# A change to a kernel

A Trainium2 kernel in Tile for eight cores. Each change is traced through the code before it is run; then its result is given, and at the end why.

## The inputs

From the reference program:

~~~python
D_MODEL = 1024
BATCH = 1
SEQ = 512
DEPTH = 2
N_MEM = 256
CONV_CH = D_MODEL // 2
CONV_WIDTH = 31
DIFF_HEADS = 4
DIFF_HEAD_DIM = 64
DIFF_V_DIM = 2 * DIFF_HEAD_DIM
DIFF_QK = DIFF_HEADS * 2 * DIFF_HEAD_DIM
DIFF_WIDTH = DIFF_HEADS * DIFF_V_DIM
IN_COLS = 2 * CONV_CH + 2 * DIFF_QK + DIFF_WIDTH
Q_BLOCK = 128
REL_BUCKETS = 32
REL_MAX_DIST = 128
RWKV_HEAD_DIM = 64
RWKV_HEADS = D_MODEL // RWKV_HEAD_DIM
DECAY_LORA = 64
ICLR_LORA = 64
GATE_LORA = 160
GN_EPS = 64e-5
XATTN_HEADS = 4
XATTN_HEAD_DIM = D_MODEL // XATTN_HEADS
FFN_HIDDEN = 4 * D_MODEL
N_EVEN = (DEPTH + 1) // 2
N_ODD = DEPTH // 2
NORM_EPS = 1e-6
kernel_name = 'hybrid_conv_diffattn_rwkv7_encoder'
~~~

The reference program's inputs, by name, type and shape, before any split over the cores:

~~~text
x: bfloat16 [1, 512, 1024]
mem: bfloat16 [1, 256, 1024]
rel_bias_table: bfloat16 [32, 4]
norm_mix: bfloat16 [2, 1024]
norm_xattn: bfloat16 [2, 1024]
norm_mem: bfloat16 [2, 1024]
norm_ffn: bfloat16 [2, 1024]
norm_final: bfloat16 [1024]
ab_w_in: bfloat16 [1, 1024, 2560]
ab_w_out: bfloat16 [1, 1024, 1024]
conv_w: bfloat16 [1, 31, 512]
conv_b: bfloat16 [1, 512]
conv_ln_g: bfloat16 [1, 512]
conv_ln_b: bfloat16 [1, 512]
diff_lq1: bfloat16 [1, 64]
diff_lk1: bfloat16 [1, 64]
diff_lq2: bfloat16 [1, 64]
diff_lk2: bfloat16 [1, 64]
diff_subln_g: bfloat16 [1, 128]
rwkv_mu: bfloat16 [1, 6, 1024]
rwkv_w_r: bfloat16 [1, 1024, 1024]
rwkv_w_k: bfloat16 [1, 1024, 1024]
rwkv_w_v: bfloat16 [1, 1024, 1024]
rwkv_w_o: bfloat16 [1, 1024, 1024]
rwkv_w0: bfloat16 [1, 2, 1024]
rwkv_w1: bfloat16 [1, 2, 1024, 64]
rwkv_w2: bfloat16 [1, 2, 64, 1024]
rwkv_a0: bfloat16 [1, 2, 1024]
rwkv_a1: bfloat16 [1, 2, 1024, 64]
rwkv_a2: bfloat16 [1, 2, 64, 1024]
rwkv_g1: bfloat16 [1, 1024, 160]
rwkv_g2: bfloat16 [1, 160, 1024]
rwkv_k_k: bfloat16 [1, 1024]
rwkv_k_a: bfloat16 [1, 1024]
rwkv_r_k: bfloat16 [1, 16, 64]
rwkv_ln_g: bfloat16 [1, 1024]
rwkv_ln_b: bfloat16 [1, 1024]
xattn_w_q: bfloat16 [2, 1024, 1024]
xattn_w_kv: bfloat16 [2, 1024, 2048]
xattn_w_o: bfloat16 [2, 1024, 1024]
ffn_w_up: bfloat16 [2, 1024, 4096]
ffn_w_down: bfloat16 [2, 4096, 1024]
~~~

## The kernel

This version passes the check below. Parts that the changes do not touch are left out, as marked.

~~~python
import math
from contextlib import ExitStack
import numpy as np
import concourse.bass as bass
from concourse import mybir
from concourse.kernels.custom_comms import mesh
ALL = ("core_a", "core_b", "hbm")
HEAD = ("core_a", "core_b")
RG = [list(range(8))]
BF = mybir.dt.bfloat16
F16 = mybir.dt.float16
F32 = mybir.dt.float32
ACT = mybir.ActivationFunctionType
OP = mybir.AluOpType
# ... lines 15 to 17 left out
def input_shard_spec():
    return {
        "rel_bias_table": (None, HEAD),
        "conv_w": (None, None, ALL),
        "conv_b": (None, ALL),
# ... lines 23 to 49 left out
def kernel(tc, ins, outs):
    nc = tc.nc
    V, S, G, T, SP = nc.vector, nc.scalar, nc.gpsimd, nc.tensor, nc.sync
# ... lines 53 to 62 left out
    fdram = nc.dram_tensor("relvec", [1, 1024], BF)
    dbgn = []
    def dbg(name, ap):
        if DBG is None:
            return
        d = nc.dram_tensor("dbg_" + name, list(ap.shape), ap.dtype)
        SP.dma_start(out=d[:], in_=ap)
        DBG.append("dbg_" + name)
    def after(dma, inst):
        if inst is not None:
# ... lines 73 to 78 left out
    with (
        tc.sbuf_pool(name="const", bufs=1) as cp,
        tc.sbuf_pool(name="wt", bufs=1) as wp,
        tc.sbuf_pool(name="act", bufs=1) as ap_,
        tc.sbuf_pool(name="tmp", bufs=1) as tp,
        tc.psum_pool(name="ps", bufs=8) as pp,
    ):
        st = ExitStack()
        l0 = st.enter_context(tc.sbuf_pool(name="l0", bufs=1))
        S.preload_act_table_set("natural_log_exp_and_others")
        pid = SP.partition_id()
        pidA = S.partition_id()
        def ps(dtype=F32, name="mm"):
            return pp.tile([128, 512 if dtype == F32 else 1024], dtype, name=name, tag="mm")
# ... lines 93 to 105 stand in the diff
            out=win[:, :, 4:6, :].rearrange("p k a c -> p k (a c)"),
# ... lines 107 to 131 stand in the diff
                SP.dma_start(
# ... lines 133 to 144 stand in the diff
        ones = cp.tile([128, 128], BF, name="ones")
        V.memset(ones[:], 1.0)
        cst = cp.tile([128, 8], F32, name="cst")
        V.memset(cst[:, 0:1], 1e-6)
        V.memset(cst[:, 1:2], 1e-5)
        V.memset(cst[:, 2:3], 64e-5 * RS * RS)
        eps6, eps5, epsg = cst[:, 0:1], cst[:, 1:2], cst[:, 2:3]
        flip = cp.tile([128, 128], BF, name="flip")
        G.memset(flip[:], 1.0)
        G.affine_select(out=flip[:], in_=flip[:], pattern=[[1, 128]], compare_op=OP.is_equal, fill=0.0, base=-127, channel_multiplier=1)
        identh = cp.tile([128, 128], F16, name="identh")
        V.tensor_copy(identh[:], ident[:])
        ident2 = cp.tile([128, 64], BF, name="ident2")
        V.tensor_tensor(out=ident2[:], in0=ident[:, 0:64], in1=ident[:, 64:128], op=OP.add)
        zero = cp.tile([128, 128], BF, name="zero")
        V.memset(zero[:], 0.0)
        gv0 = cp.tile([128, 16], F32, name="gv0")
        gv = cp.tile([128, 128], F32, name="gv")
        gv2 = cp.tile([128, 64], F32, name="gv2")
        t0 = ps(BF)
        T.transpose(t0[:, 0:16], bank0[:], ident[0:16, 0:16])
        V.tensor_copy(gv0[:], t0[:, 0:16])
        def rms(h, goff, name, g=gv):
            sq = tp.tile([128, 8, 64], BF, name="sq")
            S.activation(sq[:], h[:], ACT.Square)
            hg = tp.tile([128, 8, 64], F32, name="hg")
            V.tensor_tensor(out=hg[:], in0=h[:], in1=g[:, goff : goff + 8].unsqueeze(2).to_broadcast([128, 8, 64]), op=OP.mult)
            ss = ps()
            for k in range(8):
                T.matmul(ss[:, 0:64], ones[:], sq[:, k, :], start=(k == 0), stop=(k == 7))
            rs = tp.tile([128, 64], F32, name="rs")
            S.activation(rs[:], ss[:, 0:64], ACT.Ln, scale=1.0 / 1024, bias=eps6)
            S.activation(rs[:], rs[:], ACT.Exp, scale=-0.5)
            hn = tp.tile([128, 8, 64], F16, name="hn")
            V.tensor_tensor(out=hn[:], in0=hg[:], in1=rs[:].unsqueeze(1).to_broadcast([128, 8, 64]), op=OP.mult)
            return hn
        def gather_h(hn, name):
            hall = ap_.tile([128, 8, 512], F16, name="hall", tag="hall")
            mesh.tile_mesh_allgather_device(tc, hall[:], hn[:].rearrange("p k t -> p (k t)"), "R p f -> S p R f", replica_groups=RG)
            return hall[:].rearrange("p r (k t) -> p r k t", k=8)
        def load_big(src, name, inst):
            w = wp.tile([128, 8, 1024], BF, name=name, tag="wbig", bufs=3)
            sv = src.rearrange("(k p) c -> p k c", p=128)
            for q in range(2):
                after(SP.dma_start(out=w[:, 4 * q : 4 * q + 4, :], in_=sv[:, 4 * q : 4 * q + 4, :]), inst)
            return w
        def big(w, *acts):
            o = ps()
            n = 8 * len(acts)
            for d in range(8):
                for i, (a, k) in enumerate((a, k) for a in acts for k in range(8)):
                    T.matmul(o[:, d * 64 : d * 64 + 64], w[:, k, d * 128 : d * 128 + 128], a[:, k, :], start=(i == 0), stop=(i == n - 1))
            return o
        XT = wp.tile([128, 8, 512], BF, name="XT", tag="u8", bufs=3)
        xsq = wp.tile([128, 8, 512], BF, name="xsq", tag="u8", bufs=3)
        for t in range(4):
            t0 = ps(BF)
# ... lines 202 to 284 stand in the diff
            s_ = s4[t]
            mx = l0.tile([128, 1], F32, name="mx", bufs=2)
            V.reduce_max(out=mx[:], in_=s_[:], axis=AX.X)
            V.tensor_scalar(out=mx[:], in0=mx[:], scalar1=-1.0, scalar2=None, op0=OP.mult)
            p_ = l0.tile([128, 512], F16, name="p_", bufs=3)
            sm = l0.tile([128, 1], F32, name="sm", bufs=2)
            S.activation(p_[:], s_[:], ACT.Exp, bias=mx[:], accum_out=sm[:])
# ... lines 292 to 310 stand in the diff
            ev = S.copy if t % 2 else V.tensor_copy
            ev(pT[:, :, t * 128 : t * 128 + 128], tt[:, 0:512].rearrange("p (j q) -> p j q", j=4))
        po = ps()
        for t in range(4):
# ... lines 315 to 321 stand in the diff
        lam_init = 0.8 - 0.6 * math.exp(0.0)
        lp = l0.tile([128, 2], BF, name="lp", bufs=1)
        V.memset(lp[:], 0.0)
        V.tensor_tensor(out=lp[0:64, 0:1], in0=gv2[0:64, 43:44], in1=gv2[0:64, 44:45], op=OP.mult)
        V.tensor_tensor(out=lp[64:128, 1:2], in0=gv2[64:128, 43:44], in1=gv2[64:128, 44:45], op=OP.mult)
        t0 = ps()
        T.matmul(t0[:, 0:2], ones[:], lp[:], start=True, stop=True)
        le = l0.tile([128, 2], F32, name="le", bufs=1)
        S.activation(le[:], t0[:, 0:2], ACT.Exp)
        nlam = cp.tile([128, 1], F32, name="nlam")
        V.tensor_tensor(out=nlam[:], in0=le[:, 1:2], in1=le[:, 0:1], op=OP.subtract)
        V.tensor_scalar(out=nlam[:], in0=nlam[:], scalar1=-lam_init, scalar2=None, op0=OP.add)
        subg = cp.tile([128, 1], F32, name="subg")
        V.tensor_scalar(out=subg[:], in0=gv2[:, 9:10], scalar1=1.0 - lam_init, scalar2=None, op0=OP.mult)
        hres = ap_.tile([128, 8, 64], F32, name="hres", tag="hres", bufs=2)
        t0 = ps(BF)
# ... lines 338 to 378 stand in the diff
        T.matmul(oo[:], zero[:], XT[:, 0, :], start=True, stop=False)
        def out_half(ks):
            for d in range(8):
                for a in (mhi, mlo):
# ... lines 383 to 440 stand in the diff
        dq = l0.tile([128, 256], BF, name="dq", bufs=1)
        S.activation(dq[:], dv[:].rearrange("p h t -> p (h t)"), ACT.Square)
        t0 = ps()
        T.matmul(t0[:, 0:256], ones[:], dq[:], start=True, stop=True)
        dr = l0.tile([128, 256], F32, name="dr", bufs=1)
        S.activation(dr[:], t0[:, 0:256], ACT.Ln, scale=1.0 / 128, bias=eps6)
        S.activation(dr[:], dr[:], ACT.Exp, scale=-0.5)
        V.scalar_tensor_tensor(
            out=mixf[:, 4:8, :], in0=dv[:], scalar=subg[:], in1=dr[:].rearrange("p (h t) -> p h t", h=4), op0=OP.mult, op1=OP.mult
        )
        S.copy(mhi[:, 4:8, :], mixf[:, 4:8, :])
        V.tensor_tensor(out=mlo[:, 4:8, :], in0=mixf[:, 4:8, :], in1=mhi[:, 4:8, :], op=OP.subtract)
        wq = load_big(ins["xattn_w_q"][0], "wq0", c_i)
        wo = load_big(ins["xattn_w_o"][0], "wo0", or_i)
        def load_ffn(l, inst):
            wu = wp.tile([128, 8, 512], BF, name="wup")
            after(SP.dma_start(out=wu[:], in_=ins["ffn_w_up"][l].rearrange("(k p) c -> p k c", p=128)), inst)
            wd = wp.tile([128, 4, 1024], BF, name="wdn")
            after(SP.dma_start(out=wd[:], in_=ins["ffn_w_down"][l].rearrange("(k p) c -> p k c", p=128)), inst)
            wup.append(wu)
            wdn.append(wd)
        wup, wdn = [], []
        load_ffn(0, or_i)
        def residual(o, h):
            h2 = ap_.tile([128, 8, 64], F32, name="hres", tag="hres", bufs=2)
            V.tensor_tensor(out=h2[:], in0=o[:].rearrange("p (k t) -> p k t", k=8), in1=h[:], op=OP.add)
            return h2
        def xattn(l, h, wq, wo):
            hg = tp.tile([128, 8, 64], F32, name="hg")
            V.tensor_tensor(out=hg[:], in0=h[:], in1=gv[:, 16 + 8 * l : 24 + 8 * l].unsqueeze(2).to_broadcast([128, 8, 64]), op=OP.mult)
            hi = tp.tile([128, 8, 64], F16, name="hi")
            S.copy(hi[:], hg[:])
            lo = tp.tile([128, 8, 64], F16, name="lo")
            V.tensor_tensor(out=lo[:], in0=hg[:], in1=hi[:], op=OP.subtract)
            sq = tp.tile([128, 8, 64], BF, name="sq")
            S.activation(sq[:], h[:], ACT.Square)
            q_ = big(wq, hi, lo)
            ss = ps()
            for e in range(2):
                for k in range(8):
                    T.matmul(ss[64 * e : 64 * e + 64, 0:1], sq[:, k, :], ones[:, 0:1], start=(k == 0), stop=(k == 7))
            rs = tp.tile([128, 2], F32, name="rsc")
            S.activation(rs[:, 0:1], ss[:, 0:1], ACT.Ln, scale=1.0 / 1024, bias=eps6)
            S.activation(rs[:, 0:1], rs[:, 0:1], ACT.Exp, scale=-0.5)
            V.tensor_scalar(out=rs[:, 1:2], in0=rs[:, 0:1], scalar1=-1.0, scalar2=None, op0=OP.mult)
            qx = tp.tile([128, 8, 64], F16, name="qx")
            S.activation(qx[:].rearrange("p k t -> p (k t)"), q_[:], ACT.Copy, scale=1.0 / 16)
            ql = tp.tile([128, 8, 64], F16, name="ql")
            V.scalar_tensor_tensor(out=ql[:].rearrange("p k t -> p (k t)"), in0=q_[:], scalar=1.0 / 16, in1=qx[:].rearrange("p k t -> p (k t)"), op0=OP.mult, op1=OP.subtract)
            kva = KV[l]
            s_ = ps()
            for h_ in range(4):
                o_ = s_[64 * (h_ // 2) : 64 * (h_ // 2) + 64, 256 * (h_ % 2) : 256 * (h_ % 2) + 256]
                kts = (2 * h_, 2 * h_ + 1)
                prods = [(qx[:, t, :], kva[:, t, 0:256]) for t in kts] + [(qx[:, t, :], kva[:, t, 512:768]) for t in kts] + [(ql[:, t, :], kva[:, t, 0:256]) for t in kts]
# ... lines 496 to 504 left out
            for s in range(2):
                S.activation(p_[:, 256 * s : 256 * s + 256], s_[:, 256 * s : 256 * s + 256], ACT.Exp, scale=rs[:, 0:1], bias=mx[:, s : s + 1], accum_out=sm[:, s : s + 1])
                V.reciprocal(sm[:, s : s + 1], sm[:, s : s + 1])
                V.tensor_scalar(out=p_[:, 256 * s : 256 * s + 256], in0=p_[:, 256 * s : 256 * s + 256], scalar1=sm[:, s : s + 1], scalar2=None, op0=OP.mult)
                for j in range(2):
                    T.transpose(tt[:, (2 * s + j) * 128 : (2 * s + j) * 128 + 128], p_[:, 256 * s + 128 * j : 256 * s + 128 * j + 128], identh[:])
            V.tensor_copy(pt[:].rearrange("p s j q -> p (s j q)"), tt[:, 0:512])
            po = ps()
            for h_ in range(4):
                for i in range(2):
                    kt = 2 * h_ + i
                    for j in range(2):
                        T.matmul(
                            po[:, kt * 64 : kt * 64 + 64],
                            kva[:, kt, 256 + 128 * j : 384 + 128 * j],
# ... lines 520 to 524 left out
            S.copy(ox[:].rearrange("p k t -> p (k t)"), po[:])
            return residual(big(wo, ox), h)
        def ffn(l, h):
# ... lines 528 to 532 left out
            first = None
            for m in range(4):
# ... lines 535 to 538 left out
                r_i = S.activation(rl[:], o[:], ACT.Relu, scale=0.125)
                first = first or r_i
# ... lines 541 to 543 left out
            for d in range(8):
# ... lines 545 to 547 left out
                ev = S.copy if d % 2 else V.tensor_copy
                ev(fs[:, :, d, :], o[:].rearrange("p (s t) -> p s t", s=8))
                if d % 4 == 3:
                    mesh.tile_mesh_alltoall_device(tc, fr[:, d // 4], fs[:, :, d - 3 : d + 1, :].rearrange("p s d t -> p s (d t)"), replica_groups=RG)
            o = ps()
            for q in range(2):
                for r in range(8):
                    last = T.matmul(o[:, 256 * q : 256 * q + 256], i64[:], fr[:, q, r, :], start=(r == 0), stop=(r == 7))
            h = residual(o, h)
            sf.close()
            return h, first
        out_half(range(4, 8))
        T.matmul(oo[:], zero[:], XT[:, 0, :], start=False, stop=True)
# ... lines 561 to 563 left out
        i64 = cp.tile([128, 128], F16, name="i64")
        V.tensor_scalar(out=i64[:], in0=ident[:], scalar1=64.0, scalar2=None, op0=OP.mult)
        masks = cp.tile([128, 4, 128], BF, name="masks")
        G.dma_start(out=masks[:], in_=msk_d.rearrange("p (m c) -> p m c", m=4))
        bones = cp.tile([128, 128], BF, name="bones")
# ... lines 569 to 571 left out
        nidh = cp.tile([128, 128], F16, name="nidh")
        V.tensor_scalar(out=nidh[:], in0=ident[:], scalar1=-1.0, scalar2=None, op0=OP.mult)
        cent = cp.tile([128, 128], F16, name="cent")
        V.scalar_tensor_tensor(out=cent[:], in0=bones[:], scalar=-1.0 / 64, in1=ident[:], op0=OP.mult, op1=OP.add)
        bank3 = cp.tile([128, 128], BF, name="bank3")
        G.memset(bank3[:], 0.0)
# ... lines 578 to 587 left out
        ):
            after(SP.dma_start(out=bank3[a:b, :], in_=src), u_i)
        t0 = ps(BF)
        T.transpose(t0[:, 0:128], bank3[:], ident[:])
        gv3 = cp.tile([128, 128], F32, name="gv3")
        V.tensor_copy(gv3[:], t0[:, 0:128])
        h2 = xattn(0, h1, wq, wo)
        gather_kv(1)
# ... lines 596 to 598 left out
        if "h3x" in ins:
            h3 = ap_.tile([128, 8, 64], F32, name="hres", tag="hres", bufs=2)
            h3b = tp.tile([128, 8, 64], BF, name="h3b")
            acc = None
            for q in range(3):
                SP.dma_start(out=h3b[:], in_=ins["h3x"][q])
                if q == 0:
                    V.tensor_copy(h3[:], h3b[:])
                else:
                    V.tensor_tensor(out=h3[:], in0=h3[:], in1=h3b[:], op=OP.add)
        wr_ = ins["rwkv_w_r"][0], ins["rwkv_w_k"][0], ins["rwkv_w_v"][0]
        wraw = wp.tile([128, 8, 484], BF, name="wraw", tag="u8", bufs=3)
        G.memset(wraw[:, :, 384:484], 0.0)
        for i in range(3):
            after(SP.dma_start(out=wraw[:, :, i * 128 : i * 128 + 128], in_=wr_[i].rearrange("(k p) c -> p k c", p=128)), or_i)
        for i, nm in enumerate(("rwkv_w1", "rwkv_a1")):
            src = ins[nm][0].rearrange("z (k p) c -> p z k c", p=128)[:, bass.ds(pid // 4, 1), :, bass.ds((pid % 4) * 16, 16)]
            after(SP.dma_start(out=wraw[:, :, 384 + 32 * i : 400 + 32 * i].unsqueeze(1), in_=src), or_i)
        g1v = ins["rwkv_g1"][0].rearrange("(k p) c -> p k c", p=128)
        after(SP.dma_start(out=wraw[:, :, 448:464], in_=g1v[:, :, bass.ds(pid * 16, 16)]), or_i)
        after(SP.dma_start(out=wraw[:, :, 480:484], in_=g1v[:, :, bass.ds(pid * 4 + 128, 4)]), or_i)
        wB = wp.tile([128, 8, 484], F16, name="wB", tag="u8", bufs=3)
        wA = wp.tile([128, 8, 484], F16, name="wA", tag="u8", bufs=3)
        muh = cp.tile([128, 48], F32, name="muh")
        muc = cp.tile([128, 48], F32, name="muc")
        G.tensor_scalar(out=muh[:], in0=gv3[:, 72:120], scalar1=0.5, scalar2=None, op0=OP.mult)
        G.tensor_scalar(out=muc[:], in0=gv3[:, 72:120], scalar1=-1.0, scalar2=1.0, op0=OP.mult, op1=OP.add)
        for lo, hi, mi in ((128, 256, 2), (384, 416, 1), (416, 448, 4), (448, 484, 5), (0, 128, 0), (256, 384, 3)):
            for w_, m_, e_ in ((wB, muh, V), (wA, muc, G)):
                e_.tensor_tensor(
                    out=w_[:, :, lo:hi], in0=wraw[:, :, lo:hi], in1=m_[:, 8 * mi : 8 * mi + 8].unsqueeze(2).to_broadcast([128, 8, hi - lo]), op=OP.mult
                )
        lw2 = wp.tile([128, 2, 128], BF, name="lw2")
        lg2 = wp.tile([128, 2, 128], BF, name="lg2")
        G.memset(lg2[:, 1, :], 0.0)
        for i, nm in enumerate(("rwkv_w2", "rwkv_a2")):
            after(SP.dma_start(out=lw2[:, i, :], in_=ins[nm][0].rearrange("z r c -> (z r) c")), or_i)
        after(SP.dma_start(out=lg2[:, 0, :], in_=ins["rwkv_g2"][0, 0:128, :]), or_i)
        for r in range(8):
            after(SP.dma_start(out=lg2[16 * r : 16 * r + 4, 1, :], in_=ins["rwkv_g2"][0, 128 + 4 * r : 132 + 4 * r, :]), or_i)
        w_o = load_big(ins["rwkv_w_o"][0], "w_o", last1)
        wq1 = load_big(ins["xattn_w_q"][1], "wq1", last1)
# ... lines 641 to 644 left out
        hs = wp.tile([128, 8, 8, 64], F16, name="hs", tag="u8", bufs=3)
        V.tensor_tensor(out=hs[:, 1:8, :, 0:1], in0=HN[:, 0:7, :, 63:64], in1=HN[:, 1:8, :, 1:2], op=OP.add)
        V.tensor_copy(hs[:, 0, :, 0:1], HN[:, 0, :, 1:2])
        V.tensor_tensor(out=hs[:, 0:7, :, 63:64], in0=HN[:, 0:7, :, 62:63], in1=HN[:, 1:8, :, 0:1], op=OP.add)
        V.tensor_copy(hs[:, 7, :, 63:64], HN[:, 7, :, 62:63])
        for k in range(8):
            V.tensor_tensor(out=hs[:, :, k, 1:63], in0=HN[:, :, k, 0:62], in1=HN[:, :, k, 2:64], op=OP.add)
# ... lines 652 to 660 left out
        S.activation(kq[:], kp[:], ACT.Square, scale=gv3[:, 4:5])
        kT_ = rp_.tile([128, 512], F16, name="kT_")
        k_i = S.copy(kT_[:], kp[:])
        load_ffn(1, k_i)
        wo1 = load_big(ins["xattn_w_o"][1], "wo1", k_i)
        kk = rp_.tile([128, 512], F32, name="kk", tag="f512", bufs=5)
        V.tensor_scalar(out=kk[:], in0=kp[:], scalar1=gv3[:, 4:5], scalar2=None, op0=OP.mult)
        pl = shifted(384, 100)
        t0 = ps()
        T.matmul(t0[:], bones[:], kq[:], start=True, stop=True)
        kr = rp_.tile([128, 512], F32, name="kr", tag="f512", bufs=5)
        V.tensor_scalar(out=kr[:], in0=t0[:], scalar1=1e-24, scalar2=None, op0=OP.max)
        S.activation(kr[:], kr[:], ACT.Ln)
        kr_i = S.activation(kr[:], kr[:], ACT.Exp, scale=-0.5)
        kkn = rp_.tile([128, 512], F16, name="kkn")
        V.tensor_tensor(out=kkn[:], in0=kk[:], in1=kr[:], op=OP.mult)
        lsc = cp.tile([128, 1], F32, name="lsc")
        G.memset(lsc[:], 0.5)
        G.memset(lsc[0:32, :], 1.0)
# ... lines 680 to 682 left out
        tn = S.activation(lsg[0:100, :], pl[0:100, :], ACT.Tanh, scale=lsc[0:100, :])
        after(tn, ld)
        lor = rp_.tile([16, 4, 512], F16, name="lor", tag="a4")
        G.memset(lor[:, 3, :], 0.0)
        V.tensor_copy(lor[:, 1, :], pl[32:48, :])
        V.tensor_copy(lor[:, 0, :], lsg[0:16, :])
        V.tensor_scalar(out=lor[:, 2, :], in0=lsg[64:80, :], scalar1=0.5, scalar2=0.5, op0=OP.mult, op1=OP.add)
        V.tensor_scalar(out=lor[0:4, 3, :], in0=lsg[96:100, :], scalar1=0.5, scalar2=0.5, op0=OP.mult, op1=OP.add)
# ... lines 691 to 698 left out
        t0 = ps(F16)
# ... lines 700 to 704 left out
        V.tensor_scalar(out=nw0[:], in0=gv3[:, 0:4], scalar1=0.5, scalar2=None, op0=OP.mult)
        rk16 = cp.tile([128, 1], F32, name="rk16")
        V.tensor_scalar(out=rk16[:], in0=gv3[:, 6:7], scalar1=1.0 / RS, scalar2=None, op0=OP.mult)
        oka = cp.tile([128, 1], F32, name="oka")
        V.tensor_scalar(out=oka[:], in0=gv3[:, 5:6], scalar1=-1.0, scalar2=1.0, op0=OP.mult, op1=OP.add)
# ... lines 710 to 779 left out
        ks = rp_.tile([128, 512], F32, name="ks", tag="f512", bufs=5)
        G.tensor_tensor(out=ks[:], in0=kd[:, 0, :], in1=kd[:, 1, :], op=OP.add)
        V.scalar_tensor_tensor(out=bo[:], in0=rS[:], scalar=rk16[:], in1=ks[:], op0=OP.mult, op1=OP.mult)
        t0 = ps()
        T.matmul(t0[:], bones[:], bo[:], start=True, stop=True)
        bon = rp_.tile([128, 512], F16, name="bon")
        V.tensor_tensor(out=bon[:], in0=t0[:], in1=vT[:], op=OP.mult)
# ... lines 787 to 851 left out
        py = pp.tile([128, 512], F32, name="py", tag="mm")
# ... lines 853 to 925 left out
        t0 = ps()
# ... lines 927 to 931 left out
        V.scalar_tensor_tensor(out=yc[:], in0=pyc[:], scalar=gv3[:, 7:8], in1=yr[:], op0=OP.mult, op1=OP.mult)
        V.scalar_tensor_tensor(out=yc[:], in0=yc[:], scalar=gv3[:, 8:9], in1=bon[:], op0=OP.add, op1=OP.add)
        ysend = rp_.tile([128, 8, 64], F16, name="ysend")
        V.tensor_tensor(out=ysend[:].rearrange("p s t -> p (s t)"), in0=yc[:], in1=gt[:], op=OP.mult)
# ... lines 936 to 945 left out
        t0 = ps(F16)
# ... lines 947 to 952 left out
        SP.dma_start(out=outs[0].rearrange("o (r p) f -> p (o r) f", p=64), in_=fin[:])
~~~

## The check

Each version is built for the chip and then run in the instruction-level simulator with its race detector on. The run must end, and the outputs must be finite and agree with the reference within bounds. A version can fail by a data race, a semaphore race, a deadlock, NaN or inf, wrong values, a read of memory that it has not written, or a refusal by the build. The simulator fills memory that was never written with NaN and refuses most reads of bytes that still belong to an earlier tile. Tile gives a tile its slot at its first write; tiles of one tag take their slots in the order in which the code first writes them, while other ready work may be reordered; a deadlock over slots is found when the kernel is built. The race detector takes semaphore waits and drains, with what follows from them, as order. Queue order serves between TensorE's matmuls and transposes, except in the row-tile case below; on another engine it does not order a compute instruction's write after an earlier compute instruction's read, whatever the distance. It also counts as data races, when nothing orders them, two engines on one PSUM bank and 32-partition quadrant, reads included; two matmuls from different row tiles of one tiling mode into one bank and quadrant; and two Pool instructions in which different Q7 cores both read or both write the same 16 partitions, the cores being counted from each operand's start partition. A wait on an engine's compute instruction covers its earlier compute instructions. Most reads of SBUF or PSUM bytes last written under another tensor's name are refused, padding included.

## Change 1, to the kernel above

~~~diff
--- before.py
+++ after.py
@@ -93,13 +93,13 @@
         xf = wp.tile([128, 4, 1024], BF, name="xf", tag="u8", bufs=3)
         xv = ins["x"][0].rearrange("(t p) d -> p t d", p=128)
         bank0 = cp.tile([16, 128], BF, name="bank0")
-        S.dma_start(out=bank0[:], in_=ins["norm_mix"].rearrange("l (k p) -> (l k) p", p=128))
+        G.dma_start(out=bank0[:], in_=ins["norm_mix"].rearrange("l (k p) -> (l k) p", p=128))
         for t in range(4):
             (SP if t % 2 == 0 else S).dma_start(out=xf[:, t, :], in_=xv[:, t, :])
         win = l0.tile([128, 8, 6, 64], BF, name="win", tag="win")
         w_in = ins["ab_w_in"][0]
         w4 = w_in[:, 0:2048].rearrange("(k p) (g c) -> p k g c", p=128, g=4)
-        for g in (2, 3, 0, 1):
+        for g in (0, 1, 2, 3):
             e_, p_id = (SP, pid) if g % 2 == 0 else (S, pidA)
             e_.dma_start(out=win[:, :, g, :], in_=w4[:, :, g, bass.ds(p_id * 64, 64)])
         SP.dma_start(
@@ -107,25 +107,21 @@
             in_=w_in[:, 2048:2560].rearrange("(k p) (h c) -> p k h c", p=128, c=128)[:, :, bass.ds(pid // 2, 1), :],
         )
         tabT = l0.tile([32, 1], BF, name="tabT")
-        SP.dma_start(out=tabT[:], in_=ins["rel_bias_table"][:])
         ohs = l0.tile([32, 1024], BF, name="ohs", tag="t2", bufs=2)
+        bank2 = cp.tile([128, 128], BF, name="bank2")
+        bank = cp.tile([128, 128], BF, name="bank")
+        V.memset(bank2[:], 0.0)
+        V.memset(bank[:], 0.0)
+        cw = ins["conv_w"][0]
         G.dma_start(out=ohs[:], in_=oh_d[:])
-        bank2 = cp.tile([128, 128], BF, name="bank2")
-        G.memset(bank2[:], 0.0)
-        cw = ins["conv_w"][0]
-        SP.dma_start(out=bank2[10:25, :].rearrange("j (two c) -> j two c", two=2), in_=cw[0:30, :].rearrange("(j two) c -> j two c", two=2))
-        SP.dma_start(out=bank2[25:26, 0:64], in_=cw[30:31, :])
-        SP.dma_start(out=bank2[42:43, 0:64], in_=ins["conv_b"][:])
-        SP.dma_start(out=bank2[26:34, 0:64], in_=ins["conv_ln_g"].rearrange("o (r c) -> (o r) c", c=64))
-        SP.dma_start(out=bank2[34:42, 0:64], in_=ins["conv_ln_b"].rearrange("o (r c) -> (o r) c", c=64))
-        SP.dma_start(out=bank2[43:44, 0:64], in_=ins["diff_lq1"][:])
-        SP.dma_start(out=bank2[43:44, 64:128], in_=ins["diff_lq2"][:])
-        SP.dma_start(out=bank2[44:45, 0:64], in_=ins["diff_lk1"][:])
-        SP.dma_start(out=bank2[44:45, 64:128], in_=ins["diff_lk2"][:])
-        SP.dma_start(out=bank2[9:10, :], in_=ins["diff_subln_g"][:])
-        bank = cp.tile([128, 128], BF, name="bank")
-        G.memset(bank[:], 0.0)
+        G.dma_start(out=tabT[:], in_=ins["rel_bias_table"][:])
+        G.dma_start(out=bank2[10:25, :].rearrange("j (two c) -> j two c", two=2), in_=cw[0:30, :].rearrange("(j two) c -> j two c", two=2))
+        G.dma_start(out=bank2[25:26, 0:64], in_=cw[30:31, :])
+        memt = ap_.tile([128, 2, 1024], BF, name="memt", tag="kva")
+        S.dma_start(out=memt[:], in_=ins["mem"][0].rearrange("(j p) d -> p j d", p=128))
         SP.dma_start(out=bank[32:48, :], in_=ins["norm_mem"].rearrange("l (k p) -> (l k) p", p=128))
+        SP.dma_start(out=bank[16:32, :], in_=ins["norm_xattn"].rearrange("l (k p) -> (l k) p", p=128))
+        SP.dma_start(out=bank[48:64, :], in_=ins["norm_ffn"].rearrange("l (k p) -> (l k) p", p=128))
         wkv = ap_.tile([128, 2, 8, 2, 128], BF, name="wkv", tag="hall")
         def load_wkv(l):
             for q in range(2):
@@ -133,12 +129,19 @@
                     out=wkv[:, l, :, q, :],
                     in_=ins["xattn_w_kv"][l][:, q * 1024 : q * 1024 + 1024].rearrange("(k p) c -> p k c", p=128)[:, :, bass.ds(pid * 128, 128)],
                 )
+        for e in range(2):
+            SP.dma_start(out=bank2[42:43, 64 * e : 64 * e + 64], in_=ins["conv_b"][:])
         load_wkv(0)
-        SP.dma_start(out=bank[16:32, :], in_=ins["norm_xattn"].rearrange("l (k p) -> (l k) p", p=128))
-        SP.dma_start(out=bank[48:64, :], in_=ins["norm_ffn"].rearrange("l (k p) -> (l k) p", p=128))
-        load_wkv(1)
+        SP.dma_start(out=bank2[26:30, :], in_=ins["conv_ln_g"].rearrange("o (k p) -> (o k) p", p=128))
+        SP.dma_start(out=bank2[30:34, :], in_=ins["conv_ln_b"].rearrange("o (k p) -> (o k) p", p=128))
+        SP.dma_start(out=bank2[43:44, 0:64], in_=ins["diff_lq1"][:])
+        SP.dma_start(out=bank2[43:44, 64:128], in_=ins["diff_lq2"][:])
+        SP.dma_start(out=bank2[44:45, 0:64], in_=ins["diff_lk1"][:])
+        SP.dma_start(out=bank2[44:45, 64:128], in_=ins["diff_lk2"][:])
+        SP.dma_start(out=bank2[9:10, :], in_=ins["diff_subln_g"][:])
         xt = l0.tile([64, 1024], BF, name="xt", tag="t2", bufs=2)
         SP.dma_start(out=xt[:], in_=ins["x"][0, bass.ds(pid * 64, 64), :])
+        load_wkv(1)
         ident = cp.tile([128, 128], BF, name="ident")
         G.memset(ident[:], 1.0)
         G.affine_select(out=ident[:], in_=ident[:], pattern=[[-1, 128]], compare_op=OP.is_equal, fill=0.0, base=0, channel_multiplier=1)
@@ -202,83 +205,161 @@
             for k in range(8):
                 T.transpose(t0[:, k * 128 : k * 128 + 128], xf[:, t, k * 128 : k * 128 + 128], ident[:])
             (S.copy if t % 2 else V.tensor_copy)(XT[:, :, t * 128 : t * 128 + 128], t0[:].rearrange("p (k t) -> p k t", k=8))
+        fsb = l0.tile([1, 1024], BF, name="fsb", tag="fsb")
+        for q in range(2):
+            t0 = ps()
+            T.matmul(t0[0:1, :], tabT[:], ohs[:, q * 512 : q * 512 + 512], start=True, stop=True)
+            S.copy(fsb[:, q * 512 : q * 512 + 512], t0[0:1, :])
+        SP.dma_start(out=fdram[:], in_=fsb[:])
+        strip = l0.tile([128, 896], BF, name="strip")
+        fap = bass.AP(fdram, 0, [[1, 128], [1, 896]])
+        SP.dma_start(out=strip[:], in_=fap)
         whi = l0.tile([128, 3, 8, 128], F16, name="whi", tag="whi")
         wlo = l0.tile([128, 3, 8, 128], F16, name="wlo", tag="wlo")
-        for g in (1, 0, 2):
+        def prep(g, e_):
             wf = l0.tile([128, 8, 128], F32, name="wf", tag="wf", bufs=2)
-            (V if g == 1 else G).tensor_tensor(
+            e_.tensor_tensor(
                 out=wf[:],
                 in0=win[:, :, 2 * g : 2 * g + 2, :].rearrange("p k a c -> p k (a c)"),
                 in1=gv0[:, 0:8].unsqueeze(2).to_broadcast([128, 8, 128]),
                 op=OP.mult,
             )
             S.copy(whi[:, g], wf[:])
+            return wf
+        def prep_lo(g, wf):
             V.tensor_tensor(out=wlo[:, g], in0=wf[:], in1=whi[:, g], op=OP.subtract)
-            if g == 1:
-                for k in range(8):
-                    if k % 2:
-                        S.activation(xsq[:, k, :], XT[:, k, :], ACT.Square)
-                    else:
-                        V.tensor_tensor(out=xsq[:, k, :], in0=XT[:, k, :], in1=XT[:, k, :], op=OP.mult)
-        def proj0(g):
-            o = ps()
+        def xsquare(ks, e_):
+            for k in ks:
+                if e_ is S:
+                    S.activation(xsq[:, k, :], XT[:, k, :], ACT.Square)
+                else:
+                    e_.tensor_tensor(out=xsq[:, k, :], in0=XT[:, k, :], in1=XT[:, k, :], op=OP.mult)
+        def proj_part(o, w, g, first, last):
             for k in range(8):
-                T.matmul(o[:], whi[:, g, k, :], XT[:, k, :], start=(k == 0), stop=False)
-            for k in range(8):
-                T.matmul(o[:], wlo[:, g, k, :], XT[:, k, :], start=False, stop=(k == 7))
-            return o
-        pqk = proj0(1)
+                T.matmul(o[:], w[:, g, k, :], XT[:, k, :], start=(first and k == 0), stop=(last and k == 7))
+        wf0 = prep(0, V)
+        xsquare((4, 5, 6, 7), G)
+        wf1 = prep(1, V)
+        prep_lo(0, wf0)
+        xsquare((2, 3), S)
+        xsquare((0, 1), V)
+        prep_lo(1, wf1)
+        wf2 = prep(2, G)
+        prep_lo(2, wf2)
+        pu = ps()
+        proj_part(pu, whi, 0, True, False)
+        proj_part(pu, wlo, 0, False, True)
         t0 = ps()
         for k in range(8):
             T.matmul(t0[:], ones[:], xsq[:, k, :], start=(k == 0), stop=(k == 7))
-        R0 = l0.tile([128, 512], F32, name="R0")
+        R0 = l0.tile([128, 512], F32, name="R0", tag="R0")
         S.activation(R0[:], t0[:], ACT.Ln, scale=1.0 / 1024, bias=eps6)
         S.activation(R0[:], R0[:], ACT.Exp, scale=-0.5)
-        fsb = l0.tile([1, 1024], BF, name="fsb", tag="t2", bufs=2)
-        for q in range(2):
-            t0 = ps()
-            T.matmul(t0[0:1, :], tabT[:], ohs[:, q * 512 : q * 512 + 512], start=True, stop=True)
-            V.tensor_copy(fsb[:, q * 512 : q * 512 + 512], t0[0:1, :])
-        SP.dma_start(out=fdram[:], in_=fsb[:])
-        strip = l0.tile([128, 896], BF, name="strip")
-        fap = bass.AP(fdram, 0, [[1, 128], [1, 896]])
-        SP.dma_start(out=strip[:], in_=fap)
+        pqk = ps()
+        proj_part(pqk, whi, 1, True, False)
+        proj_part(pqk, wlo, 1, False, True)
+        ug = l0.tile([128, 512], F32, name="ug", tag="f2", bufs=2)
+        u_i = V.tensor_tensor(out=ug[:], in0=pu[:], in1=R0[:], op=OP.mult)
+        w_out = load_big(ins["ab_w_out"][0], "w_out", u_i)
+        sg = l0.tile([64, 512], F32, name="sg", tag="f2", bufs=2)
+        S.activation(sg[:], ug[64:128, :], ACT.Exp, scale=-1.0)
+        V.tensor_scalar(out=sg[:], in0=sg[:], scalar1=1e18, scalar2=None, op0=OP.min)
+        S.activation(sg[:], sg[:], ACT.Ln, bias=1.0)
+        S.activation(sg[:], sg[:], ACT.Exp, scale=-1.0)
         qT = l0.tile([64, 512], F16, name="qT")
         kT = l0.tile([64, 512], F16, name="kT")
         V.scalar_tensor_tensor(out=qT[:], in0=pqk[0:64, :], scalar=0.125, in1=R0[0:64, :], op0=OP.mult, op1=OP.mult)
         V.tensor_tensor(out=kT[:], in0=pqk[64:128, :], in1=R0[64:128, :], op=OP.mult)
-        pu = proj0(0)
-        ug = l0.tile([128, 512], F32, name="ug", tag="f2", bufs=3)
-        u_i = V.tensor_tensor(out=ug[:], in0=pu[:], in1=R0[:], op=OP.mult)
-        w_out = load_big(ins["ab_w_out"][0], "w_out", u_i)
-        sg = l0.tile([64, 512], F32, name="sg", tag="f2", bufs=3)
-        S.activation(sg[:], ug[64:128, :], ACT.Exp, scale=-1.0)
-        G.tensor_scalar(out=sg[:], in0=sg[:], scalar1=1e18, scalar2=None, op0=OP.min)
-        S.activation(sg[:], sg[:], ACT.Ln, bias=1.0)
-        S.activation(sg[:], sg[:], ACT.Exp, scale=-1.0)
+        t0 = ps(BF)
+        T.transpose(t0[:, 0:128], bank2[:], ident[:])
+        V.tensor_copy(gv2[:], t0[:, 0:64])
+        cdiag = l0.tile([128, 16, 2, 64], BF, name="cdiag")
+        for e in range(2):
+            G.tensor_tensor(
+                out=cdiag[:, :, e, :],
+                in0=ident2[:].unsqueeze(1).to_broadcast([128, 16, 64]),
+                in1=gv2[:, 10:26].unsqueeze(2).to_broadcast([128, 16, 64]),
+                op=OP.mult,
+            )
+        up = l0.tile([128, 544], F16, name="up")
+        G.memset(up[:], 0.0)
+        V.tensor_tensor(out=up[0:64, 15:527], in0=ug[0:64, :], in1=sg[:], op=OP.mult)
+        V.tensor_tensor(out=up[64:128, 14:526], in0=ug[0:64, :], in1=sg[:], op=OP.mult)
         s4 = []
         for t in range(4):
             s_ = ps()
             T.matmul(s_[:], qT[:, t * 128 : t * 128 + 128], kT[:], start=True, stop=False)
             T.matmul(s_[:], flip[:], strip[:, 384 - 128 * t : 896 - 128 * t], start=False, stop=True)
             s4.append(s_)
-        pv = proj0(2)
+        pc = ps()
+        for j in range(16):
+            T.matmul(pc[:], cdiag[:, j].rearrange("p e c -> p (e c)"), up[:, 2 * j : 2 * j + 512], start=(j == 0), stop=(j == 15))
+        csend = l0.tile([128, 8, 64], F32, name="csend", tag="snd")
+        S.activation(csend[:].rearrange("p s t -> p (s t)"), pc[:], ACT.Identity, bias=gv2[:, 42:43])
+        crx = l0.tile([128, 8, 64], F32, name="crx")
+        mesh.tile_mesh_alltoall_device(tc, crx[:], csend[:], replica_groups=RG)
+        pv = ps()
+        proj_part(pv, whi, 2, True, False)
+        proj_part(pv, wlo, 2, False, True)
+        vf = l0.tile([128, 512], F16, name="vf", tag="fsb")
+        V.tensor_tensor(out=vf[:], in0=pv[:], in1=R0[:], op=OP.mult)
+        t0 = ps(F16)
+        for j in range(4):
+            T.transpose(t0[:, j * 128 : j * 128 + 128], vf[:, j * 128 : j * 128 + 128], identh[:])
+        vt = l0.tile([128, 4, 128], F16, name="vt")
+        V.tensor_copy(vt[:].rearrange("p t c -> p (t c)"), t0[:, 0:512])
         t0 = ps(BF)
-        T.transpose(t0[:, 0:128], bank2[:], ident[:])
-        V.tensor_copy(gv2[:], t0[:, 0:64])
-        cdiag = l0.tile([128, 16, 64], BF, name="cdiag")
-        G.tensor_tensor(
-            out=cdiag[:],
-            in0=ident2[:].unsqueeze(1).to_broadcast([128, 16, 64]),
-            in1=gv2[:, 10:26].unsqueeze(2).to_broadcast([128, 16, 64]),
-            op=OP.mult,
-        )
-        up = l0.tile([128, 544], F16, name="up")
-        G.memset(up[:], 0.0)
-        V.tensor_tensor(out=up[0:64, 15:527], in0=ug[0:64, :], in1=sg[:], op=OP.mult)
-        V.tensor_tensor(out=up[64:128, 14:526], in0=ug[0:64, :], in1=sg[:], op=OP.mult)
-        vf = l0.tile([128, 512], F16, name="vf", tag="t2", bufs=2)
-        V.tensor_tensor(out=vf[:], in0=pv[:], in1=R0[:], op=OP.mult)
+        T.transpose(t0[:, 0:128], bank[:], ident[:])
+        V.tensor_copy(gv[:], t0[:, 0:128])
+        mem8 = wp.tile([128, 2, 8, 256], BF, name="mem8", tag="u8", bufs=3)
+        memT, msq = mem8[:, 0], mem8[:, 1]
+        for j in range(2):
+            t0 = ps(BF)
+            for k in range(8):
+                T.transpose(t0[:, k * 128 : k * 128 + 128], memt[:, j, k * 128 : k * 128 + 128], ident[:])
+            S.copy(memT[:, :, j * 128 : j * 128 + 128], t0[:].rearrange("p (k t) -> p k t", k=8))
+        V.tensor_tensor(out=msq, in0=memT, in1=memT, op=OP.mult)
+        t1 = ps()
+        for k in range(8):
+            T.matmul(t1[:, 0:256], ones[:], msq[:, k, :], start=(k == 0), stop=(k == 7))
+        for j in range(2):
+            for k in range(8):
+                T.matmul(t1[:, 256 + j : 257 + j], msq[:, k, j * 128 : j * 128 + 128], ones[:, 0:1], start=(k == 0), stop=(k == 7))
+        mrow = l0.tile([128, 258], F32, name="mrow")
+        S.activation(mrow[:], t1[:, 0:258], ACT.Ln, scale=1.0 / 1024, bias=eps6)
+        S.activation(mrow[:], mrow[:], ACT.Exp, scale=-0.5)
+        KV, KVS = [], []
+        def gather_kv(l):
+            kva = ap_.tile([128, 8, 768], F16, name="kva")
+            mesh.tile_mesh_allgather_device(tc, kva[:], KVS[l][:], "R p f -> S p R f", replica_groups=RG)
+            KV.append(kva)
+        def kv_weights(l):
+            gm_ = gv[:, 32 + 8 * l : 40 + 8 * l].unsqueeze(2).to_broadcast([128, 8, 128])
+            kf = l0.tile([128, 8, 128], F32, name="kf", tag="wf", bufs=2)
+            G.tensor_tensor(out=kf[:], in0=wkv[:, l, :, 0, :], in1=gm_, op=OP.mult)
+            kw = l0.tile([128, 3, 8, 128], F16, name="kw", tag="win")
+            S.copy(kw[:, 0], kf[:])
+            V.tensor_tensor(out=kw[:, 1], in0=kf[:], in1=kw[:, 0], op=OP.subtract)
+            G.tensor_tensor(out=kw[:, 2], in0=wkv[:, l, :, 1, :], in1=gm_, op=OP.mult)
+            return kw
+        def kv_block(l, kw):
+            pk = ps()
+            for i in range(2):
+                for k in range(8):
+                    T.matmul(pk[:, 0:256], kw[:, i, k, :], memT[:, k, :], start=(i + k == 0), stop=(i + k == 8))
+            for j in range(2):
+                for k in range(8):
+                    T.matmul(pk[:, 256 + j * 128 : 384 + j * 128], memT[:, k, j * 128 : j * 128 + 128], kw[:, 2, k, :], start=(k == 0), stop=(k == 7))
+            kvs = ap_.tile([128, 768], F16, name="kvs", tag="kvs", bufs=2)
+            kx = l0.tile([128, 256], F32, name="kx")
+            V.tensor_tensor(out=kx[:], in0=pk[:, 0:256], in1=mrow[:, 0:256], op=OP.mult)
+            S.copy(kvs[:, 0:256], kx[:])
+            V.tensor_tensor(out=kvs[:, 512:768], in0=kx[:], in1=kvs[:, 0:256], op=OP.subtract)
+            for j in range(2):
+                S.activation(kvs[:, 256 + 128 * j : 384 + 128 * j], pk[:, 256 + j * 128 : 384 + j * 128], ACT.Copy, scale=mrow[:, 256 + j : 257 + j])
+            KVS.append(kvs)
+        kv_block(0, kv_weights(0))
+        gather_kv(0)
         pT = l0.tile([128, 4, 512], F16, name="pT", tag="wf", bufs=2)
         P4 = []
         for t in range(4):
@@ -292,19 +373,6 @@
             V.reciprocal(sm[:], sm[:])
             V.tensor_scalar(out=p_[:], in0=p_[:], scalar1=sm[:], scalar2=None, op0=OP.mult)
             P4.append(p_)
-            if t == 0:
-                pc = ps()
-                for j in range(16):
-                    T.matmul(pc[0:64, :], cdiag[:, j, :], up[:, 2 * j : 2 * j + 512], start=(j == 0), stop=(j == 15))
-                csend = l0.tile([64, 8, 64], F32, name="csend")
-                S.activation(csend[:].rearrange("p s t -> p (s t)"), pc[0:64, :], ACT.Identity, bias=gv2[0:64, 42:43])
-                crx = l0.tile([64, 8, 64], F32, name="crx")
-                mesh.tile_mesh_alltoall_device(tc, crx[:], csend[:], replica_groups=RG)
-                t0 = ps(F16)
-                for j in range(4):
-                    T.transpose(t0[:, j * 128 : j * 128 + 128], vf[:, j * 128 : j * 128 + 128], identh[:])
-                vt = l0.tile([128, 4, 128], F16, name="vt")
-                V.tensor_copy(vt[:].rearrange("p t c -> p (t c)"), t0[:, 0:512])
             tt = ps(F16)
             for j in range(4):
                 T.transpose(tt[:, j * 128 : j * 128 + 128], p_[:, j * 128 : j * 128 + 128], identh[:])
@@ -315,7 +383,7 @@
             tsl = slice(t * 128, t * 128 + 128)
             for j in range(4):
                 T.matmul(po[:, tsl], vt[:, j, :], pT[:, j, tsl], start=(j == 0), stop=(j == 3))
-        osend = l0.tile([128, 8, 64], F32, name="osend")
+        osend = l0.tile([128, 8, 64], F32, name="osend", tag="snd")
         o_i = S.copy(osend[:].rearrange("p s t -> p (s t)"), po[:])
         orx = l0.tile([128, 8, 64], F32, name="orx")
         mesh.tile_mesh_alltoall_device(tc, orx[:], osend[:], replica_groups=RG)
@@ -338,41 +406,39 @@
         for k in range(8):
             T.transpose(t0[:, k * 64 : k * 64 + 64], xt[:, k * 128 : k * 128 + 128], ident[0:64, 0:64])
         V.tensor_copy(hres[:], t0[:, 0:512].rearrange("p (k t) -> p k t", k=8))
-        mixf = l0.tile([128, 8, 64], F32, name="mixf")
+        mixf = l0.tile([128, 8, 64], F32, name="mixf", tag="R0")
         mhi = l0.tile([128, 8, 64], F16, name="mhi")
         mlo = l0.tile([128, 8, 64], F16, name="mlo")
-        crh = l0.tile([64, 8, 64], F16, name="crh")
-        c_i = V.tensor_copy(crh[:], crx[:])
+        xr = l0.tile([128, 4, 64], F32, name="xr")
+        cv_ = crx[:].rearrange("p (k e) t -> p k e t", e=2)
+        V.tensor_copy(xr[0:64], cv_[0:64, :, 0, :])
+        c_i = G.tensor_copy(xr[64:128], cv_[64:128, :, 1, :])
+        xh = l0.tile([128, 4, 64], F16, name="xh")
+        S.copy(xh[:], xr[:])
         t0 = ps()
-        for k in range(8):
-            T.matmul(t0[0:64, 0:64], ones[0:64, 0:64], crh[:, k, :], start=(k == 0), stop=(k == 7))
-        cmu = l0.tile([64, 64], F32, name="cmu", bufs=1)
-        V.tensor_scalar(out=cmu[:], in0=t0[0:64, 0:64], scalar1=-1.0 / 512, scalar2=None, op0=OP.mult)
-        xc = l0.tile([64, 8, 64], F32, name="xc", tag="f2", bufs=3)
-        V.tensor_tensor(out=xc[:], in0=crx[:], in1=cmu[:].unsqueeze(1).to_broadcast([64, 8, 64]), op=OP.add)
-        xq = l0.tile([64, 8, 64], BF, name="xq", bufs=1)
+        for k in range(4):
+            T.matmul(t0[:, 0:64], ones[:], xh[:, k, :], start=(k == 0), stop=(k == 3))
+        cmu = l0.tile([128, 64], F32, name="cmu", bufs=1)
+        V.tensor_scalar(out=cmu[:], in0=t0[:, 0:64], scalar1=-1.0 / 512, scalar2=None, op0=OP.mult)
+        xc = l0.tile([128, 4, 64], F32, name="xc")
+        V.tensor_tensor(out=xc[:], in0=xr[:], in1=cmu[:].unsqueeze(1).to_broadcast([128, 4, 64]), op=OP.add)
+        xq = l0.tile([128, 4, 64], BF, name="xq", bufs=1)
         S.activation(xq[:], xc[:], ACT.Square)
         t0 = ps()
-        for k in range(8):
-            T.matmul(t0[0:64, 0:64], ones[0:64, 0:64], xq[:, k, :], start=(k == 0), stop=(k == 7))
-        crs = l0.tile([64, 64], F32, name="crs", bufs=1)
-        S.activation(crs[:], t0[0:64, 0:64], ACT.Ln, scale=1.0 / 512, bias=eps5[0:64, :])
+        for k in range(4):
+            T.matmul(t0[:, 0:64], ones[:], xq[:, k, :], start=(k == 0), stop=(k == 3))
+        V.tensor_tensor(out=xc[:], in0=xc[:], in1=gv2[:, 26:30].unsqueeze(2).to_broadcast([128, 4, 64]), op=OP.mult)
+        crs = l0.tile([128, 64], F32, name="crs", bufs=1)
+        S.activation(crs[:], t0[:, 0:64], ACT.Ln, scale=1.0 / 512, bias=eps5)
         S.activation(crs[:], crs[:], ACT.Exp, scale=-0.5)
-        V.tensor_tensor(out=xc[:], in0=xc[:], in1=crs[:].unsqueeze(1).to_broadcast([64, 8, 64]), op=OP.mult)
-        V.tensor_tensor(out=xc[:], in0=xc[:], in1=gv2[0:64, 26:34].unsqueeze(2).to_broadcast([64, 8, 64]), op=OP.mult)
-        V.tensor_tensor(out=xc[:], in0=xc[:], in1=gv2[0:64, 34:42].unsqueeze(2).to_broadcast([64, 8, 64]), op=OP.add)
-        xs = l0.tile([64, 8, 64], F32, name="xs", tag="f2", bufs=3)
+        V.tensor_tensor(out=xc[:], in0=xc[:], in1=crs[:].unsqueeze(1).to_broadcast([128, 4, 64]), op=OP.mult)
+        V.tensor_tensor(out=xc[:], in0=xc[:], in1=gv2[:, 30:34].unsqueeze(2).to_broadcast([128, 4, 64]), op=OP.add)
+        xs = l0.tile([128, 4, 64], F32, name="xs")
         S.activation(xs[:], xc[:], ACT.Exp, scale=-1.0)
         V.tensor_scalar(out=xs[:], in0=xs[:], scalar1=1e18, scalar2=None, op0=OP.min)
         S.activation(xs[:], xs[:], ACT.Ln, bias=1.0)
         S.activation(xs[:], xs[:], ACT.Exp, scale=-1.0)
-        for e in range(2):
-            V.tensor_tensor(
-                out=mixf[64 * e : 64 * e + 64, 0:4, :],
-                in0=xc[:].rearrange("p (k e) t -> p k e t", e=2)[:, :, e, :],
-                in1=xs[:].rearrange("p (k e) t -> p k e t", e=2)[:, :, e, :],
-                op=OP.mult,
-            )
+        V.tensor_tensor(out=mixf[:, 0:4, :], in0=xc[:], in1=xs[:], op=OP.mult)
         S.copy(mhi[:, 0:4, :], mixf[:, 0:4, :])
         V.tensor_tensor(out=mlo[:, 0:4, :], in0=mixf[:, 0:4, :], in1=mhi[:, 0:4, :], op=OP.subtract)
         oo = ps()
@@ -383,58 +449,7 @@
                     for k in ks:
                         T.matmul(oo[:, d * 64 : d * 64 + 64], w_out[:, k, d * 128 : d * 128 + 128], a[:, k, :], start=False, stop=False)
         out_half(range(4))
-        t0 = ps(BF)
-        T.transpose(t0[:, 0:128], bank[:], ident[:])
-        V.tensor_copy(gv[:], t0[:, 0:128])
-        memt = l0.tile([128, 2, 1024], BF, name="memt", tag="win")
-        S.dma_start(out=memt[:], in_=ins["mem"][0].rearrange("(j p) d -> p j d", p=128))
-        mem8 = wp.tile([128, 2, 8, 256], BF, name="mem8", tag="u8", bufs=3)
-        memT, msq = mem8[:, 0], mem8[:, 1]
-        for j in range(2):
-            t0 = ps(BF)
-            for k in range(8):
-                T.transpose(t0[:, k * 128 : k * 128 + 128], memt[:, j, k * 128 : k * 128 + 128], ident[:])
-            S.copy(memT[:, :, j * 128 : j * 128 + 128], t0[:].rearrange("p (k t) -> p k t", k=8))
-        G.tensor_tensor(out=msq, in0=memT, in1=memT, op=OP.mult)
-        t1 = ps()
-        for k in range(8):
-            T.matmul(t1[:, 0:256], ones[:], msq[:, k, :], start=(k == 0), stop=(k == 7))
-        for j in range(2):
-            for k in range(8):
-                T.matmul(t1[:, 256 + j : 257 + j], msq[:, k, j * 128 : j * 128 + 128], ones[:, 0:1], start=(k == 0), stop=(k == 7))
-        mrow = l0.tile([128, 258], F32, name="mrow")
-        S.activation(mrow[:], t1[:, 0:258], ACT.Ln, scale=1.0 / 1024, bias=eps6)
-        S.activation(mrow[:], mrow[:], ACT.Exp, scale=-0.5)
-        KV, KVS = [], []
-        def gather_kv(l):
-            kva = ap_.tile([128, 8, 768], F16, name="kva")
-            mesh.tile_mesh_allgather_device(tc, kva[:], KVS[l][:], "R p f -> S p R f", replica_groups=RG)
-            KV.append(kva)
-        for l in range(2):
-            gm_ = gv[:, 32 + 8 * l : 40 + 8 * l].unsqueeze(2).to_broadcast([128, 8, 128])
-            kf = l0.tile([128, 8, 128], F32, name="kf", tag="wf", bufs=2)
-            G.tensor_tensor(out=kf[:], in0=wkv[:, l, :, 0, :], in1=gm_, op=OP.mult)
-            kw = l0.tile([128, 3, 8, 128], F16, name="kw", tag="whi")
-            S.copy(kw[:, 0], kf[:])
-            V.tensor_tensor(out=kw[:, 1], in0=kf[:], in1=kw[:, 0], op=OP.subtract)
-            G.tensor_tensor(out=kw[:, 2], in0=wkv[:, l, :, 1, :], in1=gm_, op=OP.mult)
-            pk = ps()
-            for i in range(2):
-                for k in range(8):
-                    T.matmul(pk[:, 0:256], kw[:, i, k, :], memT[:, k, :], start=(i + k == 0), stop=(i + k == 8))
-            for j in range(2):
-                for k in range(8):
-                    T.matmul(pk[:, 256 + j * 128 : 384 + j * 128], memT[:, k, j * 128 : j * 128 + 128], kw[:, 2, k, :], start=(k == 0), stop=(k == 7))
-            kvs = ap_.tile([128, 768], F16, name="kvs", tag="kvs", bufs=2)
-            kx = l0.tile([128, 256], F32, name="kx")
-            V.tensor_tensor(out=kx[:], in0=pk[:, 0:256], in1=mrow[:, 0:256], op=OP.mult)
-            S.copy(kvs[:, 0:256], kx[:])
-            V.tensor_tensor(out=kvs[:, 512:768], in0=kx[:], in1=kvs[:, 0:256], op=OP.subtract)
-            for j in range(2):
-                S.activation(kvs[:, 256 + 128 * j : 384 + 128 * j], pk[:, 256 + j * 128 : 384 + j * 128], ACT.Copy, scale=mrow[:, 256 + j : 257 + j])
-            KVS.append(kvs)
-            if l == 0:
-                gather_kv(0)
+        kv_block(1, kv_weights(1))
         dv = l0.tile([128, 4, 64], F32, name="dv", bufs=1)
         ov = orx[:].rearrange("p (h c) t -> p h c t", c=2)
         or_i = V.scalar_tensor_tensor(out=dv[:], in0=ov[:, :, 1, :], scalar=nlam[:], in1=ov[:, :, 0, :], op0=OP.mult, op1=OP.add)
~~~

### Trace

1. Hunks, in order.
- Hunk 1: `bank0` moves to the G queue, and the `win` load order changes.
- Hunk 2: `tabT` and the conv rows of `bank2` load on G, `bank`/`bank2` are cleared on V, and `memt` takes tag "kva" in `ap_`.
- Hunk 3: `conv_b` is loaded twice into row 42; `conv_ln_g`/`conv_ln_b` become four rows each (26:30, 30:34); `load_wkv(1)` moves later.
- Hunk 4: `fsb` comes early under tag "fsb" (shared with `vf`); projections run in order 0, 1, 2; "f2" drops to 2 bufs; `cdiag` becomes [128,16,2,64]; `pc`/`csend`/`crx` use 128 partitions; `kw` moves to tag "win"; the KV work for layer 0 moves before the softmax.
- Hunks 5 and 6: the old conv block leaves the loop, and `osend` shares "snd" with `csend`.
- Hunk 7: `mixf` shares "R0", and the LayerNorm runs on `xr` [128,4,64], filled half by V and half by G.
- Hunk 8: the old KV block goes; `kv_block(1, kv_weights(1))` remains after `out_half(range(4))`.

2. Does the l0 pool grow? The known deltas in bytes per partition are: "fsb" +2048, `mixf` into R0 -2048, "snd" -2048, one "f2" buffer -2048, `crh` -1024, `xr` +1024, `xh` +512, `xc` +1024, `xs` +1024, `xq` -512, `cdiag` +2048. The sum is 0. `kw` is 6144, equal to `win`. `memt` is 4096 inside `kva`'s 12288. Space is unchanged.

3. Do the conv values survive? Row 42 of `bank2` holds `conv_b` in columns 0:64 and 64:128, so `gv2[:, 42:43]` has 128 biases. `cdiag[:, j]` flattened is [128,128] with two equal column halves, so `pc` rows 0:64 and 64:128 are equal. In `crx[p, r, t]`, partition p holds channel 64r + p%64. The V copy takes r=2k for p<64, which is channel 128k+p. The G copy takes r=2k+1 for p>=64, which is 64(2k+1)+p-64 = 128k+p. `gv2[:, 26:30]` is `conv_ln_g[128k+p]`, and columns 30:34 are the bias. `ones[:]` over four k sums 512 channels, matching `-1.0 / 512`. `mixf[:, 0:4, :]` gets the same layout as the old e loop produced. Values agree.

4. Is every byte written before it is read? `bank` and `bank2` are cleared whole before their row DMAs, and both transposes follow those loads in the code. `xr` is filled by its two halves before `S.copy(xh[:], xr[:])`.

5. Can a slot tag lock up?
- "wf", two slots: first writes run wf0, wf1, wf2, kf0, pT, kf1. wf2 needs wf0, whose last reader is `prep_lo(0, wf0)`, written earlier. kf0 needs wf1, freed by `prep_lo(1, wf1)`. pT needs wf2, freed by `prep_lo(2, wf2)`. kf1 needs kf0, freed by the two `kw` writes.
- "win": `kw` for layer 0 waits for `prep(2, G)`; layer 1 waits for the layer 0 matmuls.
- "kva": `memt` ends with the `mem8` transposes, which stand before `gather_kv(0)`.
- "u8": `mem8` follows `xf`, `XT`, `xsq`, and `xf` is finished by then.
- PSUM, eight slots: four `s4` tiles stay open while `pc`, `pv`, `t0`, `t1`, `pk` pass through four slots, and each is emptied by code already written. No cycle appears.

6. Are banks and row tiles safe? `pc` changes from M=64 to M=128 with K=128, one group in one bank. The LayerNorm sums change from K=64 to K=128. `t1` and `pk` keep their groups one after another. VectorE and ScalarE both read `pk`, and Tile serializes same-bank accesses of two engines. This closes.

7. Are the moved operands legal? The G instructions touch SBUF only: `xsq`, `cdiag`, `wf`, `kf`, `kw`, `xr`. `S.copy(fsb...)` and the `ug` product read PSUM on ScalarE and VectorE. No VectorE instruction gains two SBUF inputs in different quadrants: `up[64:128, ...]` reads `ug[0:64]` and `sg`, both starting at 0.

8. The G instructions need a look at their neighbours. `c_i = G.tensor_copy(xr[64:128], cv_[64:128, :, 1, :])` has both operands starting at partition 64. By the check's counting from the operand's start, core 0 handles partitions 64-79, core 1 80-95, core 2 96-111, core 3 112-127. The other printed G compute instructions around it start at 0 and span 128 partitions: `G.tensor_tensor(out=kf[:], ...)` and `G.tensor_tensor(out=kw[:, 2], ...)`. There core 4 handles 64-79 and core 7 handles 112-127. So different cores read, and different cores write, the same 16-partition groups. Question: does a wait order the two?

9. Take `kf` of layer 1 as the neighbour. It reads `wkv`, complete early, and `gv`, written before `kv_block(0)`. It writes the slot whose last readers are `S.copy(kw[:, 0], kf[:])` and the V subtract of layer 0. Neither input nor slot depends on `xr`, so no data wait leads from the `xr` copy to it. The Trainium skill's "GPSIMD Engine Reference" says consecutive Pool instructions are no barrier between the Q7 cores: each core starts the next instruction as soon as its own share is done.

10. Could the opposite schedule close it? With `kf` of layer 1 issued first, the copy waits on `crx`, which comes from the `csend` exchange. That chain goes back through `pc` to `cdiag` and `up`, which are older Pool work, and does not include `kf` of layer 1. `kw[:, 2]` of layer 1 waits for layer 0's matmuls on `kw`, again not for the copy. If `kw[:, 2]` comes after the copy it is equally free of it. One path to order is a wait inside the mesh helper on the Pool queue; its lines are left out.

11. Does the pair need common bytes to count? The check's sentence names two Pool instructions whose different cores both read or both write the same 16 partitions, and counts reads. Two reads of common bytes carry no data hazard, so the sentence describes partition groups, not addresses. `crx` against `wkv` reads, and `xr` against `kf` writes, fit it. Whether the detector narrows this further cannot be settled from the printed code.

12. Weighing: space, slots, values and operand legality close. It is independent of the data and is expected on either placement of `kf`. The forecast is a data race reported between `G.tensor_copy(xr[64:128], ...)` and a neighbouring 128-partition Pool instruction. The remaining doubt is an unseen wait or a narrower reading of the rule.

Verdict before the run: it fails with a data race (chance of passing: 36 in 100).

### Result

The version passed the check.

## Why change 1 passed

A near version was refused by the build:

~~~text
ValueError: Not enough space for pool "l0" with 80.0625 kb per partition, max_allocated=0 in MemoryType.SB. There was 72.21875 kb per partition left
Pool allocated at kernel.py:87
~~~

From that version to this one:

~~~diff
--- before.py
+++ after.py
@@ -253,5 +253,5 @@
         for k in range(8):
             T.matmul(t0[:], ones[:], xsq[:, k, :], start=(k == 0), stop=(k == 7))
-        R0 = l0.tile([128, 512], F32, name="R0")
+        R0 = l0.tile([128, 512], F32, name="R0", tag="R0")
         S.activation(R0[:], t0[:], ACT.Ln, scale=1.0 / 1024, bias=eps6)
         S.activation(R0[:], R0[:], ACT.Exp, scale=-0.5)
@@ -259,8 +259,8 @@
         proj_part(pqk, whi, 1, True, False)
         proj_part(pqk, wlo, 1, False, True)
-        ug = l0.tile([128, 512], F32, name="ug", tag="f2", bufs=3)
+        ug = l0.tile([128, 512], F32, name="ug", tag="f2", bufs=2)
         u_i = V.tensor_tensor(out=ug[:], in0=pu[:], in1=R0[:], op=OP.mult)
         w_out = load_big(ins["ab_w_out"][0], "w_out", u_i)
-        sg = l0.tile([64, 512], F32, name="sg", tag="f2", bufs=3)
+        sg = l0.tile([64, 512], F32, name="sg", tag="f2", bufs=2)
         S.activation(sg[:], ug[64:128, :], ACT.Exp, scale=-1.0)
         V.tensor_scalar(out=sg[:], in0=sg[:], scalar1=1e18, scalar2=None, op0=OP.min)
@@ -295,5 +295,5 @@
         for j in range(16):
             T.matmul(pc[:], cdiag[:, j].rearrange("p e c -> p (e c)"), up[:, 2 * j : 2 * j + 512], start=(j == 0), stop=(j == 15))
-        csend = l0.tile([128, 8, 64], F32, name="csend")
+        csend = l0.tile([128, 8, 64], F32, name="csend", tag="snd")
         S.activation(csend[:].rearrange("p s t -> p (s t)"), pc[:], ACT.Identity, bias=gv2[:, 42:43])
         crx = l0.tile([128, 8, 64], F32, name="crx")
@@ -338,5 +338,5 @@
             kf = l0.tile([128, 8, 128], F32, name="kf", tag="wf", bufs=2)
             G.tensor_tensor(out=kf[:], in0=wkv[:, l, :, 0, :], in1=gm_, op=OP.mult)
-            kw = l0.tile([128, 3, 8, 128], F16, name="kw", tag="kw")
+            kw = l0.tile([128, 3, 8, 128], F16, name="kw", tag="win")
             S.copy(kw[:, 0], kf[:])
             V.tensor_tensor(out=kw[:, 1], in0=kf[:], in1=kw[:, 0], op=OP.subtract)
@@ -384,5 +384,5 @@
             for j in range(4):
                 T.matmul(po[:, tsl], vt[:, j, :], pT[:, j, tsl], start=(j == 0), stop=(j == 3))
-        osend = l0.tile([128, 8, 64], F32, name="osend")
+        osend = l0.tile([128, 8, 64], F32, name="osend", tag="snd")
         o_i = S.copy(osend[:].rearrange("p s t -> p (s t)"), po[:])
         orx = l0.tile([128, 8, 64], F32, name="orx")
@@ -407,5 +407,5 @@
             T.transpose(t0[:, k * 64 : k * 64 + 64], xt[:, k * 128 : k * 128 + 128], ident[0:64, 0:64])
         V.tensor_copy(hres[:], t0[:, 0:512].rearrange("p (k t) -> p k t", k=8))
-        mixf = l0.tile([128, 8, 64], F32, name="mixf")
+        mixf = l0.tile([128, 8, 64], F32, name="mixf", tag="R0")
         mhi = l0.tile([128, 8, 64], F16, name="mhi")
         mlo = l0.tile([128, 8, 64], F16, name="mlo")
~~~

The version holds at the space of pool "l0". The message says the near version asked for 80.0625 kb with 72.21875 left, 7.84375 over. The differing lines recover 12 kb:
- `kw` moves into tag "win": 3·8·128·2 = 6144 bytes, equal to `win`.
- "f2" loses one 2048-byte buffer.
- `csend`/`osend` share "snd": 2048 bytes.
- `R0`/`mixf` share "R0": 2048 bytes.

That gives 68.0625 kb, with 4.15625 spare. The three smaller savings alone give 6 kb, so `kw`'s move is indispensable, and any one of the others completes it. The rule comes from the message: a pool must fit what is left.

Each sharing is safe because the older tile's last use precedes the newer's first write. `prep(2, G)` reads `win` before `kv_weights(0)`. `vf` reads `R0` before `mixf`. The exchange of `csend` stands before `S.copy(osend...)`. "f2" now serves only `ug` and `sg`.

The Pool copy into `xr[64:128]` drew no report. No run isolates this, and the pass does not settle it for the chip.

The trace in hindsight. Step 11 read "both write the same 16 partitions" as partition groups whatever the tile, and step 12 forecast a race "on either placement of `kf`". It was assumed that nothing orders `G.tensor_copy(xr[64:128], cv_[64:128, :, 1, :])` and the neighbouring Pool work. Step 8's core map, counted from the operand's start, was right.

Step 2's zero sum recounts correctly, and it lists the three smaller savings. It counts `kw` as equal to `win` without saying that this sharing keeps 6144 bytes out of the pool. Step 5 closes "win", "wf" and "u8" soundly, but it does not check "snd", "R0" or the reduced "f2"; step 4 checks only `bank`, `bank2` and `xr`, and nothing of these tags.

To carry over. When a change enlarges tiles and merges tags to pay for it, total the pool and check each shared tag's last use against the next first write.
